# A change to a kernel

A Trainium2 kernel in raw Bass. Each change is traced through the code before it is run; then its result is given, and at the end why.

## The inputs

From the reference program:

~~~python
D_MODEL = 1024
BATCH = 1
SEQ = 256
DEPTH = 2
N_MIXERS = 2
RMS_EPS = 1e-6
FFN_HIDDEN = 2816
Q_BLOCK = 128
NEG = -1e30
MLA_HEADS = 16
MLA_Q_LORA = 384
MLA_KV_LORA = 256
MLA_NOPE = 64
MLA_ROPE = 32
MLA_V = 64
ROPE_THETA = 10000.0
NSA_HEADS = 16
NSA_GROUPS = 4
NSA_QK = 64
NSA_V = 64
CMP_BLOCK = 32
CMP_STRIDE = 16
CMP_HIDDEN = 128
SEL_BLOCK = 64
SEL_TOP_N = 16
WINDOW = 512
SEL_Q_CHUNK = 16
REL_BUCKETS = 32
REL_MAX_DIST = 128
DEPTH_2 = 1
MEM_LEN = 256
DA_HEADS = 8
DA_HEAD_DIM = 64
DA_QK = DA_HEADS * 2 * DA_HEAD_DIM
DA_V = DA_HEADS * 2 * DA_HEAD_DIM
SSD_EXPAND = 2
SSD_INNER = SSD_EXPAND * D_MODEL
SSD_HEAD_DIM = 64
SSD_HEADS = SSD_INNER // SSD_HEAD_DIM
SSD_GROUPS = 4
SSD_HEADS_PER_GROUP = SSD_HEADS // SSD_GROUPS
SSD_STATE = 128
SSD_CONV = 4
SSD_CHUNK = 128
SSD_CONV_DIM = SSD_INNER + 2 * SSD_GROUPS * SSD_STATE
XA_HEADS = 4
XA_HEAD_DIM = D_MODEL // XA_HEADS
D_FF = 2816
N_BRANCH = 2
NORM_EPS = 1e-6
SUBLN_EPS = 1e-5
_drawn_inputs = setup_inputs
def setup_inputs(seed=0):
    out = dict(first_inputs(seed))
    for name, value in second_inputs(seed + 1).items():
        if name != "x":
            out[name + "_2"] = value
    return out
def setup_inputs(seed=0):
    import zlib
    import numpy as np
    out = dict(_drawn_inputs(seed))
    spreads = {}
    factors = {'ffn_norm_a': 6.445,
     'mix_norm': 7.461,
     'ffn_norm_b': 7.504,
     'final_norm': 4.202,
     'mla_q_norm': 8.0,
     'mla_kv_norm': 8.0,
     'nsa_cmp_pos_k': 8.0,
     'ffn1_pre_g_2': 3.624,
     'ffn1_post_g_2': 5.114,
     'mix_pre_g_2': 2.88,
     'mix_post_g_2': 3.973,
     'b_gate_2': 8.0,
     'da_lambda_q1_2': 5.272,
     'da_lambda_k1_2': 8.0,
     'da_subln_g_2': 6.957,
     'ssd_conv_b_2': 3.891,
     'ssd_norm_g_2': 5.429,
     'xa_pre_g_2': 5.122,
     'xa_post_g_2': 20.623,
     'mem_norm_g_2': 3.28,
     'ffn2_pre_g_2': 31.783,
     'ffn2_post_g_2': 50.424,
     'nsa_cmp_pos_v': 4.361,
     'ssd_D_2': 8.0}
    for name, (base, spread) in spreads.items():
        noise = np.random.default_rng([zlib.crc32(name.encode()), seed]).standard_normal(out[name].shape)
        drawn = base * np.exp(spread * noise) if base else spread * noise
        out[name] = __import__('jax').numpy.asarray(drawn.astype(out[name].dtype))
    for name, factor in factors.items():
        out[name] = (out[name] * factor).astype(out[name].dtype)
    return out
~~~

## The kernel

This version passes the check below. Parts that the changes do not touch are left out, as marked.

~~~python
from contextlib import ExitStack, contextmanager
import numpy as np
import concourse.bass as bass
from concourse import mybir
F32 = mybir.dt.float32
F32R = mybir.dt.float32r
ACT = mybir.ActivationFunctionType
ALU = mybir.AluOpType
AX = mybir.AxisListType
P = 128
T = 256
D = 1024
# ... lines 13 to 48 left out
VECS = {}
# ... lines 50 to 62 left out
def const_layout():
    at = 0
    for name, n in (("ident", P), ("ones", P), ("tri", P), ("mask", T), ("cos", T), ("sin", T), ("rotate", T), ("valid", 2 * N_CMP),
# ... lines 66 to 70 left out
def shape_constants():
# ... lines 72 to 77 left out
    put("ones", np.ones((P, P)))
# ... lines 79 to 87 left out
    rotate = np.ones((P, T))
# ... lines 89 to 203 left out
        engine.wait_ge(self.sem, self.n)
class Ring:
    def __init__(self, nc, ctx, w):
        def tiles(name, dt, n):
            return [ctx.enter_context(nc.sbuf_tensor(f"{name}{s}", [P, SLOT_TILES * P], dt)) for s in range(n)]
        self.raw, self.hi, self.lo = tiles("w_raw", F32, RAW), tiles("w_hi", F32R, CUT), tiles("w_lo", F32R, CUT)
        self.loaded = [ctx.enter_context(nc.semaphore(f"w_loaded{s}")) for s in range(RAW)]
        self.hi_done, self.lo_done, self.mm_done = (
            ctx.enter_context(nc.semaphore(n)) for n in ("w_hi_done", "w_lo_done", "mm_done"))
        self.source, self.first, self.chunk0, self.end, chunks = [], {}, {}, [], 0
        for name, n, tiles, per in plan():
            self.first[name], self.chunk0[name] = len(self.source), chunks
            for i in range(n):
                self.source.append((w[name], i))
                chunks += per
                self.end.append(chunks)
        self.blocks = len(self.source)
        self.left_hi = self.left_lo = None
    def size(self, n):
        return self.source[n][0].shape[2]
    def load(self, sp, n):
        if n >= self.blocks:
            return
        if n >= RAW:
            sp.wait_ge(self.lo_done, n - RAW + 1)
        ap, i = self.source[n]
        sp.dma_start(self.raw[n % RAW][:, 0:self.size(n)], ap[i]).then_inc(self.loaded[n % RAW], 16)
    def cut_hi(self, act, n):
        if n >= self.blocks:
            return
        act.wait_ge(self.loaded[n % RAW], 16 * (n // RAW + 1))
        if n >= CUT:
            act.wait_ge(self.mm_done, self.end[n - CUT])
        act.activation(self.hi[n % CUT][:, 0:self.size(n)], self.raw[n % RAW][:, 0:self.size(n)],
                       ACT.Copy).then_inc(self.hi_done, 1)
    def cut_lo(self, dve, n):
        if n >= self.blocks:
            return
        dve.wait_ge(self.hi_done, n + 1)
        dve.tensor_tensor(self.lo[n % CUT][:, 0:self.size(n)], self.raw[n % RAW][:, 0:self.size(n)],
                          self.hi[n % CUT][:, 0:self.size(n)].bitcast(F32), ALU.subtract).then_inc(self.lo_done, 1)
    def flush_hi(self, act):
        if self.left_hi is not None:
            self.cut_hi(act, self.left_hi)
            self.left_hi = None
    def flush_lo(self, dve):
        if self.left_lo is not None:
            self.cut_lo(dve, self.left_lo)
            self.left_lo = None
    def ready(self, pe, n):
        pe.wait_ge(self.lo_done, n + 1)
    def part(self, n, at, cols=P):
        return self.hi[n % CUT][:, at:at + cols], self.lo[n % CUT][:, at:at + cols]
def product(pe, out, still, moving, start, stop):
    pe.matmul(out, still[0], moving[0], start=start, stop=False)
    pe.matmul(out, still[0], moving[1], start=False, stop=False)
    return pe.matmul(out, still[1], moving[0], start=False, stop=stop)
class Pair:
    def __init__(self, hi, lo):
        self.hi, self.lo = hi, lo
    def at(self, c, t=slice(0, T)):
        return self.hi[:, c, t], self.lo[:, c, t]
def emit(nc, w, out, stop=None):
    root = ExitStack()
    uid = [0]
    in_use = []
    opening = []
    with root:
        def make(ctx):
            def sb(name, shape, dt=F32):
                uid[0] += 1
                return ctx.enter_context(nc.sbuf_tensor(f"{name}_{uid[0]}", shape, dt))
            return sb
        @contextmanager
        def scope():
            with ExitStack() as c:
                yield make(c)
        def semaphores(*names):
            uid[0] += 1
            new = [nc.alloc_semaphore(name=f"{n}_{uid[0]}") for n in names]
# ... lines 284 to 293 stand in the diff
        mm_done = ring.mm_done
        sb = make(root)
        pair = lambda s, name, n: Pair(s(name + "_hi", [P, n, T], F32R), s(name + "_lo", [P, n, T], F32R))
        h = sb("residual", [P, DC, T])
        y8 = sb("layer_out", [P, DC, T])
        xn = pair(sb, "x", DC)
        sq = sb("squares", [P, 2, T])
        h_sum = sb("sum_of_squares", [P, T])
        inv = sb("inverse_rms", [P, T])
        inv_tok = sb("inverse_rms_tokens", [P, 2])
        root_t = sb("rms", [P, T + 2])
        vecs = sb("vecs", [P, N_VEC])
        consts = sb("consts", [P, N_CONST])
        eps_t = sb("eps", [P, 2])
        EPS = {1e-6: eps_t[:, 0:1], 1e-5: eps_t[:, 1:2]}
        bank = [root.enter_context(nc.psum_tensor(f"bank{i}", [P, 512], F32)) for i in range(8)]
        def const(name):
            at, n = CONSTS[name]
            return consts[:, at:at + n]
        def vec(name, i=0, n=1):
            at, _ = VECS[name]
            return vecs[:, at + i:at + i + n]
        ident, tri = const("ident"), const("tri")
        ones = sb("ones", [P, P])[:, :]
        consts_in = root.enter_context(nc.semaphore("consts_in"))
        class Tail:
            def __init__(self, gain=None, dst=None, total=h_sum, offset=0, squares=sq):
                self.gain, self.dst, self.total, self.offset, self.sq = gain, dst, total, offset, squares
                self.semaphores = self.given, self.hi, self.added = semaphores("given", "tail_hi", "added")
            def need(self, pe, c):
                pe.wait_ge(self.added, c + 1)
            def act(self, act, m, src):
                act.wait_ge(self.given, m + 1)
                if m >= 2:
                    act.wait_ge(self.added, m - 1)
                last = act.activation(self.sq[:, m % 2, :], src, ACT.Square)
                if self.gain:
                    last = act.activation(self.dst.hi[:, m + self.offset, :], src, ACT.Copy, scale=self.gain(m))
                last.then_inc(self.hi, 1)
            def dve(self, dve, m, src):
                dve.wait_ge(self.hi, m + 1)
                if self.gain:
                    dve.scalar_tensor_tensor(out=self.dst.lo[:, m + self.offset, :], in0=src, scalar=self.gain(m),
                                             in1=self.dst.hi[:, m + self.offset, :].bitcast(F32), op0=ALU.mult,
                                             op1=ALU.subtract)
                if m == 0:
                    dve.tensor_copy(self.total[:, :], self.sq[:, 0, :]).then_inc(self.added, 1)
                else:
                    dve.wait_ge(self.added, m)
                    dve.tensor_tensor(self.total[:, :], self.total[:, :], self.sq[:, m % 2, :], ALU.add).then_inc(self.added, 1)
        class Inverse:
            def __init__(self, n, eps=1e-6, total=h_sum, out=inv, tok=None, b=7):
                self.n, self.eps, self.total, self.out, self.tok, self.bank = n, eps, total, out, tok, bank[b]
                self.root = root_t
                self.semaphores = self.summed, self.rooted, self.inverted = semaphores("summed", "rooted", "inverted")
            def pe(self, pe):
                last = pe.matmul(self.bank[:, 0:T], ones, self.total[:, :], start=True, stop=True)
                if self.tok is not None:
                    for t in range(2):
                        last = pe.matmul(self.bank[:, T + t:T + t + 1], self.total[:, t * P:(t + 1) * P], ones[:, 0:1],
                                         start=True, stop=True)
                last.then_inc(self.summed, 1)
            def act(self, act, used=None):
                act.wait_ge(self.summed, 1)
                if used:
                    act.wait_ge(used, 1)
                n = T if self.tok is None else T + 2
                act.activation(self.root[:, 0:n], self.bank[:, 0:n], ACT.Sqrt, bias=EPS[self.eps],
                               scale=1.0 / self.n).then_inc(self.rooted, 1)
            def dve(self, dve):
                dve.wait_ge(self.rooted, 1)
                last = dve.reciprocal(self.out[:, :], self.root[:, 0:T])
                if self.tok is not None:
                    last = dve.reciprocal(self.tok[:, :], self.root[:, T:T + 2])
                last.then_inc(self.inverted, 1)
                dve.wait_ge(self.inverted, 1)
        class LastTail:
            def __init__(self, tail, m, src):
                self.tail, self.m, self.src = tail, m, src
                self.semaphores = tail.semaphores
# ... lines 374 to 421 left out
        def finish_opening():
            taken, _ = take_opening()
            with block() as b:
                @b.tensor
                def _(pe):
                    for o in taken:
                        o.pe(pe)
                @b.scalar
                def _(act):
                    for o in taken:
                        o.act(act)
                @b.vector
                def _(dve):
                    for o in taken:
                        o.dve(dve)
# ... lines 437 to 483 left out
        def project(parts, leave, inverses=(), post=None, later=None, tail=None, tail_src=None, sp_first=None,
# ... lines 485 to 496 left out
            with block() as b:
                @b.sync
                def _(sp):
                    if sp_first:
                        sp_first(sp)
                    for n in range(first_n + RAW, last_n + RAW + 1):
                        ring.load(sp, n)
                if pool:
                    @b.gpsimd
                    def _(eng):
                        pool(eng)
                @b.tensor
                def _(pe):
                    if pe_first:
                        pe_first(pe)
                    for o in taken:
                        o.pe(pe)
                    side = 0
                    if len(taken) > 1:
                        side = min(3, ring.end[first_n + 1] - c0)
                        parts[0].abreast(pe, side, x_tail.need, inverses)
                    elif taken:
                        parts[0].run(pe, 0, bank[0], x_tail.need).then_inc(mm_done, 1)
                        side = 1
                    for v in inverses if len(taken) < 2 else ():
                        v.pe(pe)
                    for i, (p, j) in enumerate(chunks):
                        if i < side:
                            continue
                        if i >= 4:
                            pe.wait_ge(left, i - 3)
                        for work in pe_at.get(i, ()):
                            work(pe)
                        p.run(pe, j, bank[i % 4]).then_inc(mm_done, 1)
                    for work in pe_at.get(end + 1, ()):
                        work(pe)
                @b.scalar
                def _(act):
                    for o in taken:
                        o.act(act)
                    ring.flush_hi(act)
                    for k, v in enumerate(inverses):
                        v.act(act, inverses[k - 1].inverted if k else None)
                    if act_first:
                        act_first(act)
                    for i in range(len(chunks)):
                        if post:
                            post(act, i, left, posted)
                        if i in tails and i < end:
                            t, m = tails[i]
                            t.act(act, m, tail_src(i))
                        if i == len(chunks) - 1:
                            ring.left_hi = ends[i] + CUT
                        elif i in ends:
                            ring.cut_hi(act, ends[i] + CUT)
                        for work in act_at.get(i, ()):
                            work(act)
                @b.vector
                def _(dve):
# ... lines 556 to 588 left out
        def ffn(name, y=None, next_gain=None):
# ... lines 590 to 601 left out
            with scope() as s:
# ... lines 603 to 607 left out
                with block() as b:
                    @b.sync
                    def _(sp):
                        loads = FC - RAW
                        with sp.Fori(0, loads // RAW) as t:
                            for j in range(RAW):
                                i = t * RAW + j
                                sp.wait_ge(ring.lo_done, i + (gu0 + 1))
                                sp.dma_start(ring.raw[raw_i(j)][:, :],
                                             w[name + "_gu"][bass.ds(i + RAW, 1)].rearrange("a p c -> (a p) c")
                                             ).then_inc(ring.loaded[raw_i(j)], 16)
                        for n in range(gu0 + RAW + loads // RAW * RAW, dn0 + 2 * DC + RAW):
                            ring.load(sp, n)
                        if name == "ffn_a0":
                            sp.wait_ge(consts_in, 16)
                    @b.tensor
                    def _(pe):
# ... lines 625 to 676 left out
                    def _(act):
# ... lines 678 to 709 left out
                    def _(dve):
# ... lines 711 to 770 left out
        def add_and_store(y, gain, factor):
# ... lines 772 to 774 left out
            with block() as b:
                @b.tensor
                def _(pe):
                    y_tail.need(pe, DC - 1)
                    one.pe(pe)
                @b.scalar
                def _(act):
                    for o in taken:
                        o.act(act)
                    one.act(act)
                @b.vector
                def _(dve):
                    for o in taken:
                        o.dve(dve)
                    one.dve(dve)
                    def add(c):
                        dve.wait_ge(normed, c + 1)
                        dve.scalar_tensor_tensor(out=h[:, c, :], in0=y[:, c, :], scalar=factor, in1=h[:, c, :],
                                                 op0=ALU.mult, op1=ALU.add).then_inc(out_ready, 1)
                    for c in range(DC + 1):
                        if c < DC:
                            dve.scalar_tensor_tensor(out=y[:, c, :], in0=y[:, c, :], scalar=gain(c), in1=inv[:, :],
                                                     op0=ALU.mult, op1=ALU.mult).then_inc(normed, 1)
                        if 0 <= c - 1 < DC:
                            add(c - 1)
                @b.sync
                def _(sp):
                    for c in range(DC):
                        sp.wait_ge(out_ready, c + 1)
                        sp.dma_start(out[:, c, :], h[:, c, :]).then_inc(stored, 16)
                    sp.wait_ge(stored, 16 * DC)
        class GroupNorm:
# ... lines 807 to 823 left out
            def sums(self, c):
                def pe(pe):
                    pe.wait_ge(self.squared, c + 1)
                    g = c // self.chunks
                    for t in range(2):
                        last = pe.matmul(bank[4 + t][:, g:g + 1], self.sqs[:, c % self.buffers, t * P:(t + 1) * P],
                                         ones[:, 0:1], start=c % self.chunks == 0, stop=c % self.chunks == self.chunks - 1)
# ... lines 831 to 899 left out
        def attention(jobs, oT, scale=1.0, causal=True, plain=False):
# ... lines 901 to 910 left out
            with scope() as s:
# ... lines 912 to 918 left out
                with block() as b:
                    @b.gpsimd
                    def _(pool):
                        pool.memset(zero[:, :], 0.0).then_inc(d_step, 1)
                    @b.tensor
                    def _(pe):
# ... lines 925 to 969 left out
                    def _(dve):
# ... lines 971 to 1002 left out
                            if 0 <= j - 1 < n:
                                weigh(j - 1)
                            if 0 <= j - 4 < n:
                                leave(j - 4)
                    @b.scalar
                    def _(act):
                        ring.flush_hi(act)
                        def exps(j):
                            if j >= NP:
                                act.wait_ge(t_ready, j - NP + 1)
                            for i, (q, at, keys) in enumerate(rows):
                                act.wait_ge(s_max, 2 * j + i + 1)
                                act.activation(pr[:, j % NP, at:at + keys], sc[:, j % 2, at:at + keys], ACT.Exp,
                                               bias=nm[:, j % 2, i:i + 1], scale=-1.0,
                                               accum_out=sm[:, j % NP, i:i + 1]).then_inc(exp_done, 1)
                        def copies(j):
                            act.wait_ge(t_ready, j + 1)
                            if j >= NT:
                                act.wait_ge(v_done, j - NT + 1)
                            act.activation(pt[:, j % NT, :], bank[2 + j % 2][:, 0:width], ACT.Copy).then_inc(pt_ready, 1)
                        def leave(j):
                            for chunk in chunks_of(j):
                                act.wait_ge(o_ready, chunk + 1)
                                act.activation(oT[:, chunk, :] if plain else oT.hi[:, chunk, :], bank[4 + chunk % 4][:, 0:T],
                                               ACT.Copy).then_inc(o_done if plain else o_hi, 1)
                        for j in range(n + 3):
                            if j < n:
                                exps(j)
                            if 0 <= j - 2 < n:
                                copies(j - 2)
                            if 0 <= j - 3 < n:
                                leave(j - 3)
        def times(dve, dst, o, r=inv, factor=1.0):
            if factor == 1.0:
                return dve.tensor_tensor(dst, o, r[:, :], ALU.mult)
            return dve.scalar_tensor_tensor(out=dst, in0=o, scalar=factor, in1=r[:, :], op0=ALU.mult, op1=ALU.mult)
        def times_tok(dve, dst, o, r=inv_tok):
            for t in range(2):
                last = dve.tensor_scalar(dst[:, t, :], o[:, t, :], r[:, t:t + 1], None, ALU.mult)
            return last
        def add_to_h(dve, steps, i, o, posted):
            return dve.tensor_tensor(h[:, i, :], o, h[:, i, :], ALU.add)
        def to_residual(name, src, k, next_gain):
            project([Part(name, "f", src.at, k, DC)], add_to_h, tail=Tail(next_gain, xn), tail_src=lambda i: h[:, i, :])
        gain = lambda name: (lambda c: vec(name, c))
        class FirstTail:
            def __init__(self):
                self.tail = Tail(gain("ffn_a0"), xn)
                self.semaphores = [*self.tail.semaphores, *semaphores("x_in_0", "x_in_1")]
                self.x_in = self.semaphores[-2:]
            def pe(self, pe):
                pass
            def act(self, act):
                act.wait_ge(self.x_in[0], 32)
                for m in range(DC):
                    if m == DC // 2:
                        ring.cut_hi(act, 0)
                        act.wait_ge(self.x_in[1], 16)
                    self.tail.act(act, m, h[:, m, :])
                ring.cut_hi(act, 1)
                ring.left_hi = 2
            def dve(self, dve):
                dve.wait_ge(self.x_in[0], 32)
                dve.wait_ge(self.x_in[1], 16)
                dve.sem_inc(self.tail.given, DC)
                for m in range(DC):
                    if m == DC - 2:
                        ring.cut_lo(dve, 0)
                    self.tail.dve(dve, m, h[:, m, :])
                ring.left_lo = 1
        def start():
            first = FirstTail()
            half = slice(0, DC // 2), slice(DC // 2, DC)
            with block() as b:
                @b.sync
                def _(sp):
                    sp.dma_start(vecs[:, :], w["vecs"]).then_inc(first.x_in[0], 16)
                    sp.dma_start(h[:, half[0], :], w["xT"][:, half[0], :]).then_inc(first.x_in[0], 16)
                    sp.dma_start(h[:, half[1], :], w["xT"][:, half[1], :]).then_inc(first.x_in[1], 16)
                    for n in range(2):
                        ring.load(sp, n)
                    sp.dma_start(consts[:, :], w["consts"]).then_inc(consts_in, 16)
                    ring.load(sp, 2)
                @b.gpsimd
                def _(pool):
                    pool.memset(ones, 1.0)
                @b.vector
                def _(dve):
                    for i, e in enumerate((1e-6, 1e-5)):
                        dve.memset(eps_t[:, i:i + 1], e)
            opening.append(first)
        def mla(next_gain):
            with scope() as s:
                q = s("q", [P, HEADS, T])
                k = s("k", [P, HEADS, T])
                v = s("v", [P, 2, D])
                with scope() as s2:
                    c_in = s2("latents", [P, 5, T])
                    cn = pair(s2, "latents", 5)
                    k_rope = s2("k_rope", [P, T])
                    tmp = s2("tmp", [P, 2, T])
                    kv_sum = s2("kv_sum", [P, T])
                    inv_kv = s2("inv_kv", [P, T])
                    q_sum = s2("q_sum", [P, T])
                    kv_squares = s2("kv_squares", [P, 2, T])
                    tail_q = Tail(lambda c: vec("cq", c), cn, total=q_sum)
                    tail_kv = Tail(lambda c: vec("ckv", c), cn, total=kv_sum, offset=3, squares=kv_squares)
                    def leave(dve, steps, i, o, posted):
                        if i < 5:
                            return times(dve, c_in[:, i, :], o)
                        turned = i - 5
                        if not turned:
                            dve.wait_ge(steps.left, i)
                        last = dve.tensor_tensor(tmp[:, turned, :], o, const(("cos", "sin")[turned]), ALU.mult)
                        if turned:
                            steps.step(dve, last)
                            steps.step(dve, dve.tensor_tensor(tmp[:, 0, :], tmp[:, 0, :], tmp[:, 1, :], ALU.add))
                            last = times(dve, k_rope[:, :], tmp[:, 0, :])
                        return last
                    project([Part("mla_in", "f", xn.at, DC, 7)], leave, inverses=[Inverse(D)],
                            tail={0: (tail_q, 0), 1: (tail_q, 1), 2: (tail_q, 2), 3: (tail_kv, 0), 4: (tail_kv, 1)},
                            tail_src=lambda i: c_in[:, i, :])
                    rotate = s2("rotate", [P, T])
                    def leave(dve, steps, i, o, posted):
                        if i < HEADS:
                            if i == 0:
                                steps.step(dve, dve.tensor_tensor(rotate[:, :], inv[:, :], const("rotate"), ALU.mult))
                            return times(dve, q[:, i, :], o, rotate)
                        if i < HEADS + 8:
                            m = i - HEADS
                            for half in range(2):
                                rows = slice(64 * half, 64 * half + 64)
                                last = dve.tensor_tensor(k[0:MLA_NOPE, 2 * m + half, :], o[rows, :], inv_kv[rows, :], ALU.mult)
                            return last
                        m = i - HEADS - 8
                        return times_tok(dve, v[:, :, m * 256:(m + 1) * 256], o)
                    def post(act, i, left, posted):
                        if i < HEADS:
                            act.activation(k[MLA_NOPE:P, i, :], k_rope[MLA_NOPE:P, :], ACT.Copy)
                    kv_at = lambda c: cn.at(3 + c)
                    project([Part("mla_uq", "f", cn.at, 3, 16), Part("mla_uk", "f", kv_at, 2, 8),
                             Part("mla_uv", "t", kv_at, 2, 4, 256)], leave, post=post,
                            inverses=[Inverse(MLA_Q, total=q_sum),
                                      Inverse(MLA_KV, total=kv_sum, out=inv_kv, tok=inv_tok, b=6)])
                oT = pair(s, "heads_out", DC)
                jobs = []
                for hd in range(HEADS):
                    c, r = hd // 2, 64 * (hd % 2)
                    jobs.append(dict(
                        scores=[(q[:, hd, :], k[:, hd, :])],
                        add=const("mask"), first=True, last=True, evict=hd % 2 == 1,
                        outs=[(c, r, 64, lambda kb, hd=hd: v[:, kb, hd * 64:hd * 64 + 64])]))
                attention(jobs, oT, scale=(MLA_NOPE + MLA_ROPE) ** -0.5)
                to_residual("mla_o", oT, DC, next_gain)
        def nsa(next_gain):
            with scope() as s:
                qT = s("q", [P, DC, T])
                k_s = s("k_sel", [P, NSA_GROUPS, T])
                k_w = s("k_win", [P, NSA_GROUPS, T])
                v_s = s("v_sel", [P, 2, 256])
                v_w = s("v_win", [P, 2, 256])
                gates = s("gates", [P, 2, 48])
                bias = s("bias", [P, HEADS, T])
                vcm = s("v_cmp", [N_CMP, NSA_GROUPS, 64])
                pTc = s("probsT_cmp", [N_CMP, HEADS, T])
                with scope() as s2:
                    kc2, vc2 = y8[:, 0:NSA_GROUPS, :], y8[:, NSA_GROUPS:2 * NSA_GROUPS, :]
                    rel = s2("rel_bias", [REL_BUCKETS + 1, HEADS])
                    ext = s2("bias_by_distance", [HEADS, TOEP])
                    tmp = s2("tmp", [P, 2, T])
                    w1 = s2("w1", [P, 2, 16, P])
# ... lines 1174 to 1176 left out
                    def sp_first(sp):
                        sp.dma_start(rel[0:REL_BUCKETS, :], w["rel_bias"]).then_inc(rel_in, 16)
                        sp.dma_start(rel[REL_BUCKETS:REL_BUCKETS + 1, :],
                                     w["consts"][0:1, CONSTS["ones"][0]:CONSTS["ones"][0] + HEADS]).then_inc(rel_in, 16)
# ... lines 1181 to 1218 left out
                    def post(act, i, left, posted):
                        if i in doubled:
                            n = doubled.index(i)
                            act.wait_ge(left, i + 1)
                            dst, _, half = place(i)
# ... lines 1224 to 1375 left out
        def two_branches(next_gain):
            with scope() as s:
                mixed = y8
                with scope() as s2:
# ... lines 1380 to 1393 left out
                    with block() as b:
                        @b.vector
                        def _(dve):
                            steps = Steps(d_step)
                            at, _ = VECS["lam"]
                            dve.tensor_tensor(prod[:, :], vecs[0:64, at:at + 4:2], vecs[0:64, at + 1:at + 4:2], ALU.mult).then_inc(lam, 1)
                            dve.tensor_scalar(g_sub[:, :], vec("subln"), 1.0 - LAM_INIT, None, ALU.mult)
                            dve.wait_ge(lam, 3)
                            for i in range(2):
                                steps.step(dve, dve.tensor_tensor(neg_lam[:, i:i + 1], ex[:, 1:2], ex[:, 0:1], ALU.subtract))
                            dve.tensor_scalar(neg_lam[:, :], neg_lam[:, :], LAM_INIT, None, ALU.subtract)
                        @b.tensor
                        def _(pe):
                            pe.wait_ge(lam, 1)
                            pe.matmul(bank[0][:, 0:2], ones[0:64, :], prod[:, :], start=True, stop=True).then_inc(lam, 1)
                        @b.scalar
                        def _(act):
                            act.wait_ge(lam, 2)
                            act.activation(ex[:, :], bank[0][:, 0:2], ACT.Exp).then_inc(lam, 1)
# ... lines 1413 to 1548 left out
        def scan(s, xs, y, bcT, dt_raw):
# ... lines 1550 to 1563 left out
            with block() as b:
                @b.scalar
                def _(act):
                    steps = Steps(step_a)
                    steps.step(act, act.activation(a_neg[:, :], vec("A_log", 0, H), ACT.Exp))
                    act.wait_ge(dt_ok, 1)
                    steps.step(act, act.activation(u[:, 1], u[:, 1], ACT.Exp))
                    act.activation(u[:, 1], u[:, 1], ACT.Ln, bias=1.0).then_inc(dt_ok, 1)
                    act.wait_ge(cs_ok, 2)
                    act.activation(decay[:, :], decay[:, :], ACT.Exp).then_inc(cs_ok, 1)
                @b.vector
                def _(dve):
# ... lines 1576 to 1609 left out
                def _(pe):
                    for j in range(8):
                        t, c4 = divmod(j, 4)
                        if j >= 4:
                            pe.wait_ge(cp, j - 3)
                        for i in range(4):
                            last = pe.transpose(bank[j % 4][:, i * P:(i + 1) * P], xs[:, 4 * c4 + i, t * P:(t + 1) * P], ident)
                        last.then_inc(tr, 1)
                        if j == 3:
                            pe.wait_ge(dt_ok, 3)
                            for t2 in range(2):
                                pe.matmul(bank[7][:, t2 * H:(t2 + 1) * H], tri, adt[:, t2, :], start=True, stop=True)
                            pe.matmul(bank[7][:, 2 * H:3 * H], ones, adt[:, 0, :], start=True, stop=True).then_inc(cs_ok, 1)
                    for g in range(SSD_GROUPS):
                        last = pe.transpose(bank[4][:, g * P:(g + 1) * P], bcT[:, g, 0:P], ident)
                    last.then_inc(tr, 1)
                    for t in range(2):
                        for g in range(SSD_GROUPS):
                            last = pe.matmul(bank[5 + t][:, g * P:(g + 1) * P], bcT[:, g, t * P:(t + 1) * P],
                                             bcT[:, SSD_GROUPS + g, t * P:(t + 1) * P], start=True, stop=True)
                        last.then_inc(cb_ok, 1)
                    pe.wait_ge(cp, 9)
                    pe.wait_ge(stt, 1)
                    for g in range(SSD_GROUPS):
                        pe.matmul(bank[g][:, :], bt[:, g, :], st[:, g * 512:(g + 1) * 512], start=True, stop=True).then_inc(stt, 1)
# ... lines 1635 to 1640 left out
            with block() as b:
# ... lines 1642 to 1646 left out
                def _(pool):
                    for k in range(quads):
                        c = bcT[:, SSD_GROUPS + k // 2, P:T]
                        wide = bass.AP(c.tensor, c.offset, [c.ap[0], [0, Q], [1, P]])
                        pool.wait_ge(carry, k + 1)
                        pool.tensor_tensor(cs1[:, k % NB, :, :], cs1[:, k % NB, :, :], wide, ALU.mult)
                        pool.wait_ge(l_ok, k + 1)
                        decayed_scores(pool, k, 1).then_inc(c_ok, 1)
                @b.tensor
                def _(pe):
# ... lines 1657 to 1686 left out
                def _(dve):
                    def minus(k):
                        dve.wait_ge(seg_ok, k + 1)
                        if k >= NB:
                            dve.wait_ge(y_ok, k - NB + 1)
                        for t in range(2):
                            if t == 1:
                                dve.wait_ge(carry, k + 1)
                            for i in range(Q):
                                hd = Q * k + i
                                dve.tensor_scalar(seg[:, k % NB, t, i, :], bank[2 * (k % 2) + t][:, i * P:(i + 1) * P],
                                                  neg_cs[:, t, hd:hd + 1], 0.0, ALU.add, ALU.min).then_inc(seg_min, 1)
                    def masked(k):
                        dve.wait_ge(l_ok, k + 1)
                        decayed_scores(dve, k, 0).then_inc(m_ok, 1)
                    def leave(k):
                        dve.wait_ge(y_ok, k + 1)
                        for i in range(2):
                            c = 2 * k + i
                            dve.scalar_tensor_tensor(out=y[:, c, :], in0=xs[:, c, :], scalar=vec("ssd_D", c),
                                                     in1=bank[4 + 2 * (k % 2) + i][:, 0:T], op0=ALU.mult,
                                                     op1=ALU.add).then_inc(y_out, 1)
                    for k in range(quads + 3):
                        if k < quads:
                            minus(k)
                        if 0 <= k - 1 < quads:
                            masked(k - 1)
                        if 0 <= k - 3 < quads:
                            leave(k - 3)
                @b.scalar
                def _(act):
                    for k in range(quads):
                        act.wait_ge(seg_ok, k + 1)
                        if k >= NB:
                            act.wait_ge(y_ok, k - NB + 1)
                        act.activation(cs1[:, k % NB, :, :], bank[2 * (k % 2) + 1][:, :].rearrange("p (i c) -> p i c", i=Q),
                                       ACT.Exp).then_inc(carry, 1)
                        act.wait_ge(seg_min, 8 * (k + 1))
                        act.activation(seg[:, k % NB, :, :, :], seg[:, k % NB, :, :, :], ACT.Exp).then_inc(l_ok, 1)
        def cross_attention(next_gain):
            with scope() as s:
                q = s("q", [P, DC, T])
                k = s("k", [P, DC, T])
                v = s("v", [P, 2, D])
                with scope() as s2:
                    mem = s2("memory", [P, DC, T])
                    mn = pair(s2, "memory", DC)
                    m_in, = semaphores("memory_in")
                    def sp_first(sp):
                        sp.dma_start(mem[:, :, :], w["memT"]).then_inc(m_in, 16)
                    norm = GroupNorm(s2, mem, mn, lambda c: vec("mem", c), DC, 1, 1e-6)
                    between = ({}, {}, {})
                    norm.into(between, [5] * DC, 6, per=4)
                    def leave(dve, steps, i, o, posted):
                        if i < DC:
                            return times(dve, q[:, i, :], o, factor=XA_HEAD_DIM ** -0.5)
                        if i < 2 * DC:
                            return dve.tensor_copy(k[:, i - DC, :], o)
                        return dve.tensor_copy(v[:, :, (i - 2 * DC) * 256:(i - 2 * DC + 1) * 256], o)
                    def act_first(act):
                        act.wait_ge(m_in, 16)
                        for c in range(DC):
                            norm.square(c)(act)
                    project([Part("xa_q", "f", xn.at, DC, DC), Part("xa_k", "f", mn.at, DC, DC, need=norm.need),
                             Part("xa_v", "t", mn.at, DC, 4, 256)], leave,
                            inverses=[Inverse(D)], sp_first=sp_first, act_first=act_first, between=between)
                oT = pair(s, "heads_out", DC)
                jobs = []
                for hd in range(XA_HEADS):
                    jobs.append(dict(
                        scores=[(q[:, 2 * hd + i, :], k[:, 2 * hd + i, :]) for i in range(2)], add=None,
                        first=True, last=True, evict=True,
                        outs=[(2 * hd + i, 0, P, lambda kb, c=2 * hd + i: v[:, kb, c * P:(c + 1) * P]) for i in range(2)]))
                attention(jobs, oT, causal=False)
                project([Part("xa_o", "f", oT.at, DC, DC)], lambda dve, steps, i, o, posted: dve.tensor_copy(y8[:, i, :], o),
                        tail=Tail(), tail_src=lambda i: y8[:, i, :])
                opening.append(AddNormed(opening[-1].tail, gain("xa_post"), 1.0, next_gain))
        def ffn_post(name, post, next_gain):
            ffn(name, y8)
            if next_gain:
                opening.append(AddNormed(opening[-1].tail, gain(post), 0.5, next_gain))
            else:
                add_and_store(y8, gain(post), 0.5)
        def ffn_final(name, next_gain):
            ffn(name)
            opening.append(FinalNorm(opening[-1].tail, gain("final"), 1.0, next_gain))
        stages = [
            ("start", start),
            ("ffn_a0", lambda: ffn("ffn_a0", None, gain("mix0"))),
            ("mla", lambda: mla(gain("ffn_b0"))),
            ("ffn_b0", lambda: ffn("ffn_b0", None, gain("ffn_a1"))),
            ("ffn_a1", lambda: ffn("ffn_a1", None, gain("mix1"))),
            ("nsa", lambda: nsa(gain("ffn_b1"))),
            ("final", lambda: ffn_final("ffn_b1", gain("ffn1_pre"))),
            ("ffn1", lambda: ffn_post("ffn1", "ffn1_post", gain("mix_pre"))),
            ("mix", lambda: two_branches(gain("xa_pre"))),
            ("xa", lambda: cross_attention(gain("ffn2_pre"))),
            ("ffn2", lambda: ffn_post("ffn2", "ffn2_post", None)),
        ]
        for name, stage in stages:
            stage()
            if stop == name and name != "ffn2":
                finish_opening()
                stored, = semaphores("stored")
                with block() as b:
                    @b.sync
                    def _(sp):
# ... lines 1794 to 1799 stand in the diff
    import concourse.bacc as bacc
    from concourse.bass_utils import run_bass_kernel_spmd
    nc = bacc.Bacc("TRN2", target_bir_lowering=False, num_devices=1)
    arrays = lay_out({k: np.asarray(v) for k, v in inputs.items()})
    w = {n: nc.dram_tensor(f"in_{n}", a.shape, mybir.dt.from_np(a.dtype), kind="ExternalInput").ap() for n, a in arrays.items()}
    w["scratch"] = nc.dram_tensor("bias_rows", [P, HEADS, T], F32, kind="Internal").ap()
    out = nc.dram_tensor("out_dram", (P, DC, T), F32, kind="ExternalOutput").ap()
    emit(nc, w, out)
    r = run_bass_kernel_spmd(nc, [{f"in_{n}": a for n, a in arrays.items()}], core_ids=[0])
    got = r.results[0]["out_dram"]
    return np.ascontiguousarray(got.transpose(2, 1, 0)).reshape(1, T, D)
~~~

## The check

Each version is built for the chip and then run in the instruction-level simulator with its race detector on. The run must end, and the outputs must be finite and agree with the reference within bounds. A version can fail by a data race, a semaphore race, a deadlock, NaN or inf, wrong values, a read of memory that it has not written, or a refusal by the build. The simulator fills memory that was never written with NaN and refuses most reads of bytes that still belong to an earlier tile.

## Change 1, to the kernel above

~~~diff
--- before.py
+++ after.py
@@ -284,10 +284,13 @@
             in_use.extend(new)
             return new
         def recycle():
+            if len(in_use) < MANY:
+                return
             kept = [x for o in opening for x in o.semaphores]
             nc.clear_and_free_semaphores([x for x in in_use if x not in kept])
             nc.all_engine_barrier()
             in_use[:] = kept
+        MANY = 80
         def block():
             return nc.Block(no_gpsimd_drain=True)
         ring = Ring(nc, root, w)
@@ -1794,6 +1797,7 @@
                         sp.dma_start(out, h[:, :, :]).then_inc(stored, 16)
                         sp.wait_ge(stored, 16)
                 break
+            print("SEMS", name, len(in_use))
             if name != "ffn2":
                 recycle()
 def kernel(**inputs):
~~~

### Trace

1. Hunk one: `recycle()` gains an early return `if len(in_use) < MANY`. On that path it skips `clear_and_free_semaphores`, `nc.all_engine_barrier()` and `in_use[:] = kept`. `MANY = 80` is bound in `emit` after the inner `def`. Hunk two adds `print("SEMS", name, len(in_use))` before the recycle call. No tile, bank or shape changes; only semaphore lifetime and the barrier between stages.

2. Is `MANY` defined when read? `recycle` is a closure, called only from the loop over `stages`, long after `MANY = 80` has run. The name resolves. The print runs on the host and issues no instruction.

3. Which boundaries lose the barrier? After `start`, `FirstTail` owns three Tail semaphores plus `x_in_0` and `x_in_1`, so `len(in_use)` is 5 from the printed calls. 5 < 80, so this recycle returns at once. `ffn`'s allocations are left out, so later boundaries cannot be counted exactly. `mla` allocates two Tails (6), three Inverses (9) and one closing Tail (3), 18 printed, plus those of `project` and `attention`. Several stages therefore pass before the list reaches 80.

4. Can an old semaphore carry a stale value into a new wait? `semaphores` calls `nc.alloc_semaphore` with a new uid for each of its own calls, and an unfreed one is not handed out again. Tail, Inverse and the rest make new objects per use, so `given`, `added` and `rooted` begin fresh. The ring's semaphores are made through `ctx.enter_context(nc.semaphore(...))` and were never in `in_use`. Delayed clearing does not alter any count waited for.

5. When clearing does happen, is it ordered as before? It follows the end of a stage's last block, and semaphores belonging to `opening` remain in `kept`. A longer list adds only semaphores of stages that ended earlier, which are no closer to their last wait. This closes.

6. Does the pool of semaphores run out? The Trainium skill gives 256 per NeuronCore. Before a stage at most 79 can remain below the threshold, or the kept few above it. The worst stage is probably `nsa` or `two_branches`, whose allocations are largely left out. The passing version already fits each alone; 79 carried plus a large stage may not fit the 256 on the core, of which some are reserved. The total cannot be formed, so a residual risk of a build refusal stays.

7. Which memory relied on the removed barrier? Within a stage, consecutive blocks had none from recycle. In `mla` the first project writes `k_rope` with `last = times(dve, k_rope[:, :], tmp[:, 0, :])`, and the second project's `post` reads it on ScalarE after the second `Inverse` has waited for `inverted`. `scope()` memory of `s2` is also released and followed by `heads_out`. Those uses do not show that the end of a block is needed, but it likely orders VectorE and ScalarE, at stage ends too. That covers `eps_t`, written by VectorE in `start` and read by ScalarE as a bias.

8. Pool is the special case: `nc.Block(no_gpsimd_drain=True)`. In `start`, `pool.memset(ones, 1.0)` carries no `then_inc`. The first reader is PE in `Inverse.pe`, `pe.matmul(self.bank[:, 0:T], ones, ...)`, inside the next stages. Previously `all_engine_barrier` stood between; now nothing printed does except the block's own end. The Trainium skill states that a sequencer-only increment is no completion signal, while a drain is. If the block end lets Pool signal without finishing its memset, this is a data race on `ones`. The block's exit code is not printed, so the point stays open.

9. Other Pool work: `attention`'s `zero` memset increments `d_step`, and `scan`'s `decayed_scores` increments `c_ok`, so those carry completion increments of their own. The outgoing DMAs in `add_and_store` are waited by `stored`. `consts` is covered by `sp.wait_ge(consts_in, 16)` in `ffn_a0`, followed by that block's end.

10. Weighing: values, shapes and waits are unaltered, and block ends likely order the engines. The riskiest new access is the PE read of `ones`; its only remaining order is the end of `start`'s block, with the Pool drain off. A race there is the first way to fail, exhaustion of semaphores the second. The former clear ran directly after a block with no barrier ahead of it, which suggests that the block end already synchronises every engine. The forecast leans narrowly towards a pass.

Verdict before the run: it passes the check (chance of passing: 57 in 100).

### Result

The version failed with a data race.

~~~text
RaceCondition: Single-core race (core 0)
READ(ones_13) without proper synchronization with prior op WRITE(ones_13) which is Pool instruction #5, but this READ is only synchronized with Pool instructions through #4.
Prior Instruction I-61 :  PL Memset out=[dt.float32@ones_13_set:[[128, 128], [1, 128]]] mode=Const constant=1065353216 
Current Instruction I-196 :  PE Matmult wait:S[added_14]>=8 out=[dt.float32@bank7_set:[[512, 128], [1, 256]]] in=[dt.float32@sum_of_squares_6_set:[[256, 128], [1, 256]], dt.float32@ones_13_set:[[128, 128], [1, 128]]] start_tensor_calc=True stop_tensor_calc=True tile_size=(128, 128) tile_position=(0, 0)  update:S[summed_17]++1
~~~

## Trying a fix

Step 8 found it: `ones_13` is `pool.memset(ones, 1.0)`, Pool #5, read by I-196 in `Inverse.pe` with Pool ordered only through #4. The writer needs ordering that survives `no_gpsimd_drain=True`; VectorE has it, through the printed `added` waits. Other printed Pool writes lead to completion increments.

~~~diff
--- before.py
+++ after.py
@@ -1087,9 +1087,7 @@
                     sp.dma_start(consts[:, :], w["consts"]).then_inc(consts_in, 16)
                     ring.load(sp, 2)
-                @b.gpsimd
-                def _(pool):
-                    pool.memset(ones, 1.0)
                 @b.vector
                 def _(dve):
+                    dve.memset(ones, 1.0)
                     for i, e in enumerate((1e-6, 1e-5)):
                         dve.memset(eps_t[:, i:i + 1], e)
~~~

The memset of `ones` moves to VectorE, beside those of `eps_t`, so the end of the `start` block orders it before every later PE read. The early return, `MANY = 80` and the print stay. No semaphore is added. Two risks remain: left-out Pool work in `nsa` or `two_branches` may have leaned on the removed barrier, and the carried semaphores may exceed what a large stage leaves free. Both seem less likely than a pass. Chance of passing: 77 in 100.

The patched version passed the check.

The run confirms that moving the memset of `ones` to VectorE removes the race, and no later fault appears; the patched version was not run on a chip. The patch cures the fault and keeps the early return, `MANY` and the print, giving up only Pool's share of the opening work. The forecast credits the end of the `start` block, whose code is left out; the printed `added` waits already order this read.

## Why change 1 failed

A write on one engine and a read on another need a completion that the reader waits for, directly or through other engines. The rule comes from the engines' separate instruction streams. Before the change, the calls in `recycle()` that the early return now skips, `nc.all_engine_barrier()` among them, supplied that order after `start`. The wait for `added` counts VectorE's work, and VectorE never waits for Pool's memset here, so it covers the memset only once VectorE issues it.

On a chip the ordering is missing too: the Trainium skill's PSUM page says that sequencer increments fire on dispatch, not completion. The memset would very likely finish long before, since the matmul follows eight tail steps, so a wrong value is improbable; not run.

The trace in hindsight. Step 10 went wrong, not step 8. Step 8 found the pair and the missing `then_inc`, but left it open. Step 10 then leaned to a pass on the guess that "the block end already synchronises every engine".

That guess took the clear's position as proof for Pool completion. The printed `no_gpsimd_drain=True` points the other way for exactly this engine, and no printed wait in `start`, `FirstTail` or `Inverse.pe` names a Pool semaphore. `FirstTail.dve` waits for `x_in` and, through the calls it makes, for ScalarE and VectorE counts.

Step 7 drew its comfort from VectorE and ScalarE handovers, which do not carry over to an undrained Pool. Step 6's worry over running out of semaphores did not come true: the failing run ended in a race, and the patched version keeps the same threshold and passed.

To carry over. When a change removes an all-engine barrier between blocks built with `no_gpsimd_drain=True`, list the memory that Pool writes or reads, with or without a `then_inc`, and for each conflicting access on another engine find the wait that orders it after Pool's work, directly or through other engines.
